# A change to a kernel

A Trainium2 kernel in raw Bass for eight cores. Each change is traced through the code before it is run; then its result is given, and at the end why.

## The reference

~~~python
import math
import jax, jax.numpy as jnp
from jax import lax
import numpy as np
D_MODEL = 1024
BATCH = 1
SEQ = 16384
DEPTH = 1
DEC_BATCH = 2
DEC_SEQ = 8192
PAST_LEN = 128
N_GROUPS = 3
WINDOWS = (128, 512, 2048)
DILATIONS = (1, 4, 16)
HEADS_PER_GROUP = 8
HEAD_DIM = 64
ATTN_WIDTH = HEADS_PER_GROUP * HEAD_DIM
QKV_WIDTH = N_GROUPS * ATTN_WIDTH
CONV_WIDTH = 512
CONV_K = 3
N_BRANCH = 2
IN_WIDTH = 3 * QKV_WIDTH + ATTN_WIDTH + 4 * CONV_WIDTH + N_BRANCH * D_MODEL
RMS_EPS = 1e-6
NEG_BIG = -1e30
kernel_name = "hybrid_dilated_attn_shortconv_encoder"
def _alibi_slopes():
    n = N_GROUPS * HEADS_PER_GROUP
    s = 2.0 ** (-8.0 * np.arange(1, n + 1) / n)
    return jnp.asarray(s.astype(np.float32).reshape(N_GROUPS, HEADS_PER_GROUP))
def _split_points():
    sizes = [QKV_WIDTH, QKV_WIDTH, QKV_WIDTH, ATTN_WIDTH,
             CONV_WIDTH, CONV_WIDTH, CONV_WIDTH, CONV_WIDTH, N_BRANCH * D_MODEL]
    return [int(v) for v in np.cumsum(sizes)[:-1]]
def _rmsnorm(x, g):
    xf = x.astype(jnp.float32)
    y = xf * lax.rsqrt(jnp.mean(xf * xf, axis=-1, keepdims=True) + RMS_EPS) * g.astype(jnp.float32)
    return y.astype(x.dtype)
def _dilated_band_attention(q, k, v, dil, radius, slopes):
    B, S, H, Dh = q.shape
    L = S // dil
    blk = radius
    nb = -(-L // blk)
    Lp = nb * blk
    def to_res(t):
        return t.reshape(B, L, dil, H, Dh).transpose(0, 2, 1, 3, 4)
    qr, kr, vr = to_res(q), to_res(k), to_res(v)
    qb = jnp.pad(qr, ((0, 0), (0, 0), (0, Lp - L), (0, 0), (0, 0))).reshape(B, dil, nb, blk, H, Dh)
    def key_windows(t):
        tp = jnp.pad(t, ((0, 0), (0, 0), (blk, blk + Lp - L), (0, 0), (0, 0)))
        tb = tp.reshape(B, dil, nb + 2, blk, H, Dh)
        return jnp.concatenate([tb[:, :, :-2], tb[:, :, 1:-1], tb[:, :, 2:]], axis=3)
    kw, vw = key_windows(kr), key_windows(vr)
    s = jnp.einsum('brnqhd,brnkhd->brhnqk', qb, kw,
                   preferred_element_type=jnp.float32) * (1.0 / math.sqrt(Dh))
    n_idx = jnp.arange(nb)[:, None, None]
    qpos = n_idx * blk + jnp.arange(blk)[None, :, None]
    kpos = (n_idx - 1) * blk + jnp.arange(3 * blk)[None, None, :]
    rel = jnp.abs(kpos - qpos)
    valid = (rel <= radius) & (kpos >= 0) & (kpos < L)
    dist = (rel * dil).astype(jnp.float32)
    bias = -slopes[:, None, None, None] * dist[None]
    s = jnp.where(valid, s + bias, NEG_BIG)
    m = jnp.max(s, axis=-1, keepdims=True)
    p = jnp.exp(s - m)
    den = jnp.sum(p, axis=-1)
    o = jnp.einsum('brhnqk,brnkhd->brnqhd', p, vw.astype(jnp.float32))
    o = o / jnp.transpose(den, (0, 1, 3, 4, 2))[..., None]
    lse = (m[..., 0] + jnp.log(den)).transpose(0, 1, 3, 4, 2)
    o = o.reshape(B, dil, Lp, H, Dh)[:, :, :L].transpose(0, 2, 1, 3, 4).reshape(B, S, H, Dh)
    lse = lse.reshape(B, dil, Lp, H)[:, :, :L].transpose(0, 2, 1, 3).reshape(B, S, H)
    return o, lse
def _layer(x, norm_g, w_in, b_gate, conv_w, w_attn_out, w_conv_out, w_o):
    B, S, _ = x.shape
    hn = _rmsnorm(x, norm_g)
    proj = jnp.einsum('bsd,de->bse', hn, w_in)
    q, k, v, z_a, hc, gb, gc, z_b, g = jnp.split(proj, _split_points(), axis=-1)
    shp = (B, S, N_GROUPS, HEADS_PER_GROUP, HEAD_DIM)
    q, k, v = q.reshape(shp), k.reshape(shp), v.reshape(shp)
    slopes = _alibi_slopes()
    outs, lses = [], []
    for gi in range(N_GROUPS):
        dil = DILATIONS[gi]
        radius = WINDOWS[gi] // (2 * dil)
        o, l = _dilated_band_attention(q[:, :, gi], k[:, :, gi], v[:, :, gi], dil, radius, slopes[gi])
        outs.append(o)
        lses.append(l)
    wts = jax.nn.softmax(jnp.stack(lses), axis=0)
    attn = jnp.einsum('gbsh,gbshd->bshd', wts, jnp.stack(outs))
    attn = attn.reshape(B, S, ATTN_WIDTH).astype(x.dtype)
    a = jnp.einsum('bsc,cd->bsd', jax.nn.silu(z_a) * attn, w_attn_out)
    u = gc * hc
    up = jnp.pad(u, ((0, 0), (1, 1), (0, 0)))
    conv = conv_w[0] * up[:, :-2] + conv_w[1] * up[:, 1:-1] + conv_w[2] * up[:, 2:]
    c = jnp.einsum('bsc,cd->bsd', jax.nn.silu(z_b) * (gb * conv), w_conv_out)
    gates = jax.nn.sigmoid(g + b_gate)
    g_a, g_c = jnp.split(gates, N_BRANCH, axis=-1)
    merged = g_a * a + g_c * c
    return x + jnp.einsum('bsd,de->bse', merged, w_o)
def setup_inputs(seed: int = 0) -> dict:
    key = jax.random.key(seed)
    ks = jax.random.split(key, 10)
    f32 = jnp.float32
    x_prompt = jax.random.normal(ks[0], (BATCH, SEQ, D_MODEL), f32)
    x_sample = jax.random.normal(ks[1], (DEC_BATCH, DEC_SEQ, D_MODEL), f32)
    norm_g = 1.0 + 0.02 * jax.random.normal(ks[2], (DEPTH, D_MODEL), f32)
    w_in = jax.random.normal(ks[3], (DEPTH, D_MODEL, IN_WIDTH), f32) * D_MODEL ** -0.5
    b_gate = 0.01 * jax.random.normal(ks[4], (DEPTH, N_BRANCH * D_MODEL), f32)
    conv_w = jax.random.normal(ks[5], (DEPTH, CONV_K, CONV_WIDTH), f32) * CONV_K ** -0.5
    w_attn_out = jax.random.normal(ks[6], (DEPTH, ATTN_WIDTH, D_MODEL), f32) * ATTN_WIDTH ** -0.5
    w_conv_out = jax.random.normal(ks[7], (DEPTH, CONV_WIDTH, D_MODEL), f32) * CONV_WIDTH ** -0.5
    w_o = jax.random.normal(ks[8], (DEPTH, D_MODEL, D_MODEL), f32) * D_MODEL ** -0.5
    final_g = 1.0 + 0.02 * jax.random.normal(ks[9], (D_MODEL,), f32)
    return {"x_prompt": x_prompt, "x_sample": x_sample, "norm_g": norm_g, "w_in": w_in,
            "b_gate": b_gate, "conv_w": conv_w, "w_attn_out": w_attn_out,
            "w_conv_out": w_conv_out, "w_o": w_o, "final_g": final_g}
def reference(x_prompt, x_sample, norm_g, w_in, b_gate, conv_w, w_attn_out, w_conv_out, w_o, final_g):
    hp, hs = x_prompt, x_sample
    for l in range(DEPTH):
        hp = _layer(hp, norm_g[l], w_in[l], b_gate[l], conv_w[l], w_attn_out[l], w_conv_out[l], w_o[l])
        hs = _layer(hs, norm_g[l], w_in[l], b_gate[l], conv_w[l], w_attn_out[l], w_conv_out[l], w_o[l])
    y_prompt = _rmsnorm(hp, final_g)
    y_sample = _rmsnorm(hs, final_g)
    return (y_prompt, y_sample)
~~~

## The kernel

This version passes the check below. Parts that the changes do not touch are left out, as marked.

~~~python
import contextlib
import heapq
import numpy as np
import ml_dtypes
import concourse.bass as bass
import concourse.mybir as mybir
from concourse.bass_utils import run_bass_kernel_spmd
F32 = mybir.dt.float32
BF16 = mybir.dt.bfloat16
AF = mybir.ActivationFunctionType
ALU = mybir.AluOpType
NCORES = 8
D = 1024
INW = 9216
TOK_CORE = 4096
# ... lines 16 to 45 stand in the diff
            valid = ad <= 64
            for h in range(8):
                e = np.exp((-sl[g, h] * DIL[g]) * ad.astype(np.float32)).astype(np.float32)
                out[g * 8 + h, :, t * 128:(t + 1) * 128] = np.where(valid, e, 0.0)
    out = out.reshape(3, 4, 2, 128, 256).transpose(1, 3, 0, 2, 4).reshape(4 * 128, 1536)
    return np.ascontiguousarray(out).astype(ml_dtypes.bfloat16)
# ... lines 52 to 58 stand in the diff
class Ref:
    __slots__ = ("a", "cells", "n")
# ... lines 61 to 64 left out
class Buf:
    def __init__(self, space, cell, byte0, ap2d, isz):
        self.space, self.cell, self.byte0, self.isz = space, cell, byte0, isz
        self.t, self.off, self.ps = ap2d.tensor, ap2d.offset, ap2d.ap[0][0]
        self.w = ap2d.ap[1][1]
        self.memo = {}
    def ap(self, col, dims, p0=0, npart=128):
        key = (col, tuple(map(tuple, dims)), p0, npart)
        if key not in self.memo:
# ... lines 74 to 76 left out
            st, n = dims[-1]
# ... lines 78 to 87 left out
    def cols(self, c0, n, p0=0, npart=128):
        return self.ap(c0, [[1, n]], p0, npart)
# ... lines 90 to 93 left out
class Recorder:
# ... lines 95 to 99 left out
    def add(self, engs, fns, cost, reads, writes, dma=None):
        o = Op()
        o.i, o.fns, o.cost, o.dma = len(self.ops), fns, cost, dma
# ... lines 103 to 192 left out
    def assign(self, order, n_sp, n_pool):
# ... lines 194 to 201 left out
        for o in order:
# ... lines 203 to 230 left out
            o.waits = list(best.items())[::-1]
# ... lines 232 to 235 left out
def build_program():
    nc = bass.Bass("TRN2", target_bir_lowering=False)
    R = Recorder()
    xw = nc.dram_tensor("xw", [XROWS, D], F32, kind="ExternalInput")
    wblk = nc.dram_tensor("wblk", [88 * 128, 1024], F32, kind="ExternalInput")
# ... lines 241 to 245 left out
    y_d = nc.dram_tensor("y", [TOK_CORE, D], F32, kind="ExternalOutput")
    ck_d = nc.dram_tensor("ck", [12 * 128, 2048], BF16)
    cv_d = nc.dram_tensor("cv", [12 * 128, 16 * VB_T], BF16)
    NSP, NPOOL = 48, 24
# ... lines 250 to 257 stand in the diff
        cf_t = sb("cf", [128, 64], F32)
        stat_t = sb("stat", [128, 32], F32)
        cbf_t = sb("cbfs", [128, 512], BF16)
        patt_t = sb("patt", [128, 384], BF16)
        ps_t = es.enter_context(nc.psum_tensor("ps", [128, 4096], F32))
        sem = {n: es.enter_context(nc.semaphore("s_" + n)) for n in ("pe", "act", "dve", "pool", "rt")}
# ... lines 264 to 267 left out
        hnT = Buf("hnT", 128, 0, hnT_t[:], 2)
# ... lines 269 to 275 left out
        def yb(kb, nbytes, dt):
            lo = int(kb * 1024)
            assert lo % 32 == 0 and lo + nbytes <= YB, (kb, nbytes)
            a = Y_t[:, lo // 2:(lo + nbytes) // 2]
            if dt == F32:
                a = a.bitcast(F32)
            return Buf("Y", 128, lo, a, 4 if dt == F32 else 2)
        bankv = [Buf("ps", 2048, 2048 * b, ps_t[:, 512 * b:512 * (b + 1)], 4) for b in range(8)]
        bankb = [Buf("ps", 2048, 2048 * b, ps_t[:, 512 * b:512 * (b + 1)].bitcast(BF16), 2) for b in range(8)]
        bank2 = [Buf("ps", 2048, 2048 * b, ps_t[:, 512 * b:512 * (b + 2)], 4) for b in range(7)]
        gattn = yb(0, 16384, BF16)
        gconv = yb(16, 16384, BF16)
        ktV = [yb(32, 8192, BF16), yb(56, 8192, BF16)]
        qtV = [yb(40, 4096, BF16), yb(64, 4096, BF16)]
        vbV = [yb(44, 12288, BF16), yb(68, 12288, BF16)]
        vbF = [yb(44, 12288, F32), yb(68, 12288, F32)]
        accV = yb(80, 16384, F32)
# ... lines 293 to 308 stand in the diff
        woV = yb(72, 16384, BF16)
        gb0 = yb(0, 4096, F32)
        land = [yb(k, 4096, F32) for k in (4, 8, 12, 20, 84, 88, 92, 96, 100)]
        landc = {"i": 0}
        xt0 = land[:4]
        xn0 = [yb(k, 2048, BF16) for k in (24, 26, 30)]
        jk0 = yb(28, 2048, BF16)
# ... lines 316 to 322 stand in the diff
        def c_act(n):
            return 0.17 + n * 0.00084
# ... lines 325 to 339 left out
        def tt(out, a, b, op, fast=False, eng="dve"):
            R.add(eng, [lambda e: e.tensor_tensor(out=out.a, in0=a.a, in1=b.a, op=op)],
                  c_dve2(out.n) if fast else c_dve(out.n), [a, b], [out])
        def stt(out, a, scalar, b, op0, op1, eng="dve"):
            rd = [a, b]
            sc = scalar
            if isinstance(scalar, Ref):
                rd.append(scalar)
                sc = scalar.a
            R.add(eng, [lambda e: e.scalar_tensor_tensor(out=out.a, in0=a.a, scalar=sc, in1=b.a, op0=op0, op1=op1)],
                  c_dve(out.n), rd, [out])
        def ts(eng, out, a, s1, s2, op0, op1=None, cost=None):
            rd = [a]
            sc1 = s1
            if isinstance(s1, Ref):
                rd.append(s1)
                sc1 = s1.a
            kw = {"op1": op1} if op1 is not None else {}
            R.add(eng, [lambda e: e.tensor_scalar(out=out.a, in0=a.a, scalar1=sc1, scalar2=s2, op0=op0, **kw)],
                  cost if cost is not None else c_dve(out.n), rd, [out])
        def copy(out, in_, engs=("act", "dve"), dcost=None):
            if isinstance(engs, str):
                engs = (engs,)
            costs = tuple(c_act(in_.n) if n == "act" else (dcost or c_dve(in_.n)) for n in engs)
            o = R.add(engs, None, costs, [in_], [out])
            def fn(e):
                if o.eng == "act":
                    return e.activation(out=out.a, in_=in_.a, func=AF.Copy)
# ... lines 368 to 374 stand in the diff
                rd[id(m[1])] = m[1]
                rd[id(m[2])] = m[2]
            fns = [(lambda e, m=m: e.matmul(m[0].a, lhsT=m[1].a, rhs=m[2].a, start=m[3], stop=m[4])) for m in mms]
            R.add("pe", fns, sum(mm_cost(m[2].n, m[5]) for m in mms), list(rd.values()), writes)
        fence = {"n": 0}
        def tiled(mms, banks, give=None, take=None):
# ... lines 381 to 393 left out
            R.add("pe", fns, 0.19 + sum(0.0275 if m[2].n == 128 else 0.017 for m in mms), list(rd.values()),
                  [bankv[b].cols(0, 512) for b in banks])
        def transposes(pairs, writes):
            rd = {id(i): i for _, i in pairs}
            fns = [(lambda e, o=o, i=i: e.transpose(out=o.a, in_=i.a, identity=ident.a)) for o, i in pairs]
            R.add("pe", fns, 0.0575 * len(pairs), list(rd.values()) + [ident], writes)
        def dma(q, out, in_, reads, writes, us):
# ... lines 401 to 428 stand in the diff
        def conv_group(h, ct):
            return 1 if (h, ct) == (0, 0) else 24 * h + 12 + ct
        seq = [None] * 48
        for h in range(NHALF):
            for u, (hp, g) in enumerate(UNITS[h]):
                grp = [c + g * 512 + hp * 128 for c in (C_Q, C_K, C_V)]
# ... lines 435 to 445 left out
        def wload(k, js=range(4), after=()):
            if k >= len(seq):
                return
            assert k == wst["i"] - (js[0] > 0)
            wst["i"] = k + 1
            for j, col in enumerate(seq[k]):
                if j not in js:
                    continue
                s = wslot(k, j)
                src = bass.AP(wblk, (col // 128) * 128 * 1024, [[1024, 128], [1, 1024]])
                o = wbf.cols(s * 1024, 1024)
                dma("pool", o.a, src, list(after), [o], 1.7)
        def next_land():
            landc["i"] += 1
            return land[(landc["i"] - 1) % len(land)]
# ... lines 461 to 468 left out
        def w_lhsT(s, kt):
            return wbf.cols(s * 1024 + kt * 128, 128)
# ... lines 471 to 475 left out
        def next_bank(among=None):
            return use_bank(min(among or ring["r"], key=lambda b: (ring["at"][b], b)))
        def proj(bk, s, parts):
            mms = []
            for rhs, out in parts:
                for kt in range(8):
                    mms.append((out, w_lhsT(s, kt), rhs(kt), kt == 0, kt == 7, 128))
            pe(mms, [bankv[bk].cols(0, 512)])
# ... lines 484 to 490 stand in the diff
        R_stat = {"i": 0}
        def rms_stat(src, junk):
            c0 = 2 * (R_stat["i"] % 16)
            R_stat["i"] += 1
            ms, rs = stat.cols(c0, 1), stat.cols(c0 + 1, 1)
            act(junk, src, AF.Square, scale=1.0 / 32, accum=ms)
            mh = cf.cols(CF_MH, 1)
            ts("pool", ms, ms, EPS, None, ALU.add, cost=0.25)
# ... lines 499 to 536 stand in the diff
            if g == 1:
                return 0 if first else 4, [[5 * isz, 4]]
# ... lines 539 to 550 stand in the diff
            else:
                dma("sp", k.a, kd, [rk], [k], 0.15 * n)
                dma("sp", v.a, vd, [rv], [v], 0.2 * n)
        def pieces(h, g, hp, par, k, by_block=()):
            sq, sk, sv = wslot(k, 0), wslot(k, 1), wslot(k, 2)
            by_chunk = [[], [], [], []]
            rest = []
            o0 = own0(h)
            kt_b, vb_b = ktV[par], vbV[par]
            def setup():
# ... lines 561 to 563 left out
                t0 = {0: h, 1: h, 2: 16 * h}[g]
                o = vbF[par].ap(t0 * VB_T // 2 + 32, ones + [[1, 32]])
                R.add("pool", [lambda e: e.memset(o.a, 1.0019378662109375)], 0.3 + 0.001 * o.n, [], [o])
                m0, mdims = tile_dims(g, h == 0, VB_T)
                copy(vb_b.ap(m0 * VB_T + 64, mdims + [[1, 64]]), patt.ap((g if h == 0 else 3 + g) * 64, [[0, nf], [1, 64]]),
# ... lines 569 to 686 stand in the diff
            rest.append(keep)
            return setup, by_chunk, rest
        def flat(h, u, k):
            hp, g = UNITS[h][u]
            s, bc, rest = pieces(h, g, hp, u % 2, k)
            return [s] + [p for c in bc for p in c] + rest
        prc = {"i": 0}
        def group(g, par, es_, c, first):
            def tiles(x):
                if g == 0:
                    n = 4 * c + x
                    return n, n, n + 1
# ... lines 699 to 704 stand in the diff
            def scores():
                mms = []
                for x in range(4):
                    q, lo, hi = tiles(x)
# ... lines 709 to 715 stand in the diff
                for hh in range(2):
                    p = pr.cols(hh * 1024, 1024)
                    act(p, bank2[2 + 2 * hh].cols(0, 1024), AF.Exp, scale=0.125)
                    p4 = pr.ap(hh * 1024, [[256, 4], [1, 256]])
                    tt(p4, p4, etv.ap(es_ * 1536 + (g * 2 + hh) * 256, [[0, 4], [1, 256]]), ALU.mult, fast=True)
            def values(phase):
                mms = []
                for wide in (True, False):
                    for x in range(4):
                        _, lo, hi = tiles(x)
                        for rt in range(2):
                            hh = rt ^ phase
                            t = (1 - rt) if wide else rt
                            c0 = 0 if wide else 64 * rt
                            n = 128 if wide else 64
                            first = wide and x == 0 and phase == 0
                            mms.append((bankv[pv[hh]].cols(x * 128 + c0, n),
                                        vbV[par].cols((lo, hi)[t] * VB_T + 64 * hh, 128, 64 * rt, 64),
                                        pr.cols(hh * 1024 + x * 256 + t * 128 + c0, n, 64 * rt, 64),
                                        first, phase == 1 and not wide and x == 3, 64))
                return mms
            def gather():
# ... lines 738 to 750 stand in the diff
                        tt(av, ov, av, ALU.add)
            return scores, probs, values, gather, pv
# ... lines 753 to 767 left out
        def fin_gate(h, sza, cc, th):
            bk = next_bank()
# ... lines 770 to 790 left out
        def load_et(i, after=()):
            o = etv.cols((i % 2) * 1536, 1536)
            dma("sp", o.a, bass.AP(et_d, (i % 4) * 128 * 1536, [[1536, 128], [1, 1536]]), list(after), [o], 1.25)
# ... lines 794 to 798 left out
        def attention(h, more=()):
            fin = []
            for u in range(12):
# ... lines 802 to 828 left out
                while nxt:
                    nxt.pop(0)()
                if gi == 2 and u < 11:
                    fin = [(lambda cc=cc, hp=hp, k=k2: fin_both(h, hp, wslot(k, 3), cc)) for cc in range(4)]
            wload(k2, (3,))
# ... lines 834 to 840 stand in the diff
            hcs, thb = hcs_[k].cols(0, 512), thb_[k].cols(0, 512)
            bs = [next_bank() for _ in range(4)]
            for b_, j in zip(bs, (0, 1, 3, 2)):
# ... lines 844 to 851 stand in the diff
        def conv_end(h, ct, buf=conv_buf[0]):
            u_, gz, hcs_, _, ca = buf
            s_hc, s_gc = (wslot(conv_group(h, ct), j) for j in range(2))
            cw = [cf.cols(CF_CW + ct * 3 + k, 1) for k in range(3)]
# ... lines 856 to 875 stand in the diff
            ring["r"] = tuple(range(8))
            for ct in range(w, 4):
                R.tag = "conv%d.%d" % (h, ct)
                if ct > w:
                    wload(conv_group(h, ct) + 1)
# ... lines 881 to 887 left out
        def merge(h):
            base = 24 * h + 16
            ring["r"] = tuple(range(8))
            for dt_ in range(8):
                R.tag = "merge%d.%d" % (h, dt_)
                s_ga, s_gc, s_o = (wslot(base + dt_, j) for j in range(3))
                wload(base + dt_ + 1)
# ... lines 895 to 901 stand in the diff
                        o = woV.cols(d_ * 1024, 1024)
                        dma("pool", o.a, bass.AP(wblk, (80 + d_) * 128 * 1024, [[1024, 128], [1, 1024]]), [], [o], 1.7)
                for cc in range(4):
# ... lines 905 to 907 left out
                    bs = [next_bank() for _ in range(4)]
# ... lines 909 to 917 left out
                    stt(tga, tga, 1.0, o_a, ALU.add, ALU.mult)
                    stt(tgc, tgc, 1.0, o_c, ALU.add, ALU.mult)
                    tt(mergedV.cols(cc * 4096 + dt_ * 512, 512), tga, tgc, ALU.add)
        otc = {"i": 0}
        def out_tile(h, p, b0):
# ... lines 923 to 930 stand in the diff
                     d_ == 0, d_ == 7, 128) for d_ in range(8)], [o])
# ... lines 932 to 938 stand in the diff
        g_in, ones = grow.cols(0, 1024, 0, 1), one.cols(0, 128, 0, 1)
        dma("sp", g_in.a, bass.AP(gvec, 0, [[D, 1], [1, D]]), [], [g_in], 0.1)
        dma("sp", ident.a, bass.AP(cbf_d, 384, [[512, 128], [1, 128]]), [], [ident], 0.2)
        R.add("dve", [lambda e: e.memset(ones.a, 1.0)], 0.1, [], [ones])
# ... lines 943 to 948 left out
        def ln_bank():
            bcount["i"] += 1
            return 2 + bcount["i"] % 2
# ... lines 952 to 966 left out
        setup, chunks, rest = pieces(0, 0, 0, 0, 0, by_block=(0, 1))
        setup()
        for c in range(4):
            R.tag = "start%d" % c
            for p in range(4 * c, 4 * c + 4):
                if c > 1:
                    ln_own(p, ln_bank())
            for f in chunks[c]:
# ... lines 975 to 991 stand in the diff
            attention(h, [halo(c) for c in range(4)] if h == 0 else ())
            conv(h)
            merge(h)
            R.tag = "out%d" % h
            load_vec(fgvec, fgV)
# ... lines 997 to 1008 stand in the diff
                    if p >= 4:
                        nxt.pop(0)()
                for f in rest0:
                    f()
# ... lines 1013 to 1026 stand in the diff
        engs = ("pe", "act", "dve", "pool")
        needed = {n: set() for n in engs}
# ... lines 1029 to 1060 left out
            for kind, name in (("sp", "sync"), ("act", "scalar"), ("dve", "vector"), ("pe", "tensor"), ("pool", "gpsimd")):
# ... lines 1062 to 1092 left out
    cw = np.asarray(conv_w, np.float32)[0].reshape(3, 4, 128).transpose(2, 1, 0).reshape(128, 12)
    cbf = np.ascontiguousarray(np.concatenate([_CACHE["pat"], _CACHE["idn"]], axis=1))
    in_maps = []
    for (sid, t0, S) in lay:
# ... lines 1097 to 1114 left out
~~~

## The check

Each version is built for the chip and then run in the instruction-level simulator with its race detector on. The run must end, and the outputs must be finite and agree with the reference within bounds. A version can fail by a data race, a semaphore race, a deadlock, NaN or inf, wrong values, a read of memory that it has not written, or a refusal by the build. The simulator fills memory that was never written with NaN and refuses most reads of bytes that still belong to an earlier tile. The race detector takes semaphore waits and drains, with what follows from them, as order. Queue order serves between TensorE's matmuls and transposes, except in the row-tile case below; on another engine it does not order a compute instruction's write after an earlier compute instruction's read, whatever the distance. It also counts as data races, when nothing orders them, two engines on one PSUM bank and 32-partition quadrant, reads included; two matmuls from different row tiles of one tiling mode into one bank and quadrant; and two Pool instructions in which different Q7 cores both read or both write the same 16 partitions, the cores being counted from each operand's start partition. A wait on an engine's compute instruction covers its earlier compute instructions. Most reads of SBUF or PSUM bytes last written under another tensor's name are refused, padding included.

## Change 1, to the kernel above

~~~diff
--- before.py
+++ after.py
@@ -16,30 +16,22 @@
 NHALF = 2
 NOWN = 2048
 WIN = 4096
+HST = 4352
 XROWS = 6144
 EPS = 1e-6
 DIL = (1, 4, 16)
 VB_T = 192
 C_Q, C_K, C_V, C_ZA, C_HC, C_GB, C_GC, C_ZB, C_G = 0, 1536, 3072, 4608, 5120, 5632, 6144, 6656, 7168
 CF_HB, CF_CW, CF_FL, CF_BG, CF_MH = 0, 16, 28, 32, 48
-R16 = [4 * (p % 4) + p // 4 for p in range(16)]
-SLOT = ({0: 0, 1: 1, 2: 2, 3: 3}, {2: 2, 3: 3, 4: 0, 5: 1})
 def _slopes():
     n = 24
     s = 2.0 ** (-8.0 * np.arange(1, n + 1) / n)
     return s.astype(np.float32).reshape(3, 8)
-def _tile_off(g):
-    idx = np.arange(128)
-    if g == 0:
-        return 16 * (4 * (idx // 64) + idx % 4) + np.array(R16)[idx % 64 // 4]
-    if g == 1:
-        return 4 * (16 * (idx // 64) + idx % 16) + idx % 64 // 16
-    return idx
 def _etab():
     sl = _slopes()
     out = np.zeros((24, 128, 256), np.float32)
+    off = np.arange(128)
     for g in range(3):
-        off = _tile_off(g).astype(np.int64)
         for t, base in enumerate((-64, 64)):
             delta = (off[:, None] + base) - off[None, :]
             ad = np.abs(delta)
@@ -52,7 +44,7 @@
 def _patterns():
     p = np.zeros((128, 6, 64), np.float32)
     for g in range(3):
-        lower = _tile_off(g) < 64
+        lower = np.arange(128) < 64
         p[:, g, :] = lower[:, None]
         p[:, 3 + g, :] = (~lower)[:, None]
     return p.astype(ml_dtypes.bfloat16).reshape(128, 6 * 64)
@@ -250,8 +242,8 @@
     with contextlib.ExitStack() as es:
         def sb(name, shape, dt):
             return es.enter_context(nc.sbuf_tensor(name, shape, dt))
-        YB = 119 * 1024
-        hnT_t = sb("hnT", [128, 8 * WIN], BF16)
+        YB = 115 * 1024
+        hnT_t = sb("hnT", [128, 8 * HST], BF16)
         wbf_t = sb("wbf", [128, 8 * 1024], BF16)
         et_t = sb("et", [128, 2 * 1536], BF16)
         Y_t = sb("Y", [128, YB // 2], BF16)
@@ -293,16 +285,15 @@
         prV = [yb(96 + 4 * i, 4096, BF16) for i in range(2)]
         rscV = [yb(104 + 2 * i, 2048, F32) for i in range(2)]
         thV = [yb(108 + 2 * i, 2048, F32) for i in range(2)]
-        thL = thV + [yb(116.5, 2048, F32), yb(54, 2048, F32)]
-        vtV = yb(112, 5120, BF16)
+        thL = thV + [yb(28, 2048, F32), yb(30, 2048, F32)]
         uV = yb(32, 8320, F32)
         gzV = yb(40.25, 8192, F32)
         hcsV = [yb(48.25 + 2 * i, 2048, F32) for i in range(2)]
-        thbV = [yb(112 + 2 * i, 2048, F32) for i in range(2)]
+        thbV = [yb(112, 2048, F32), yb(52.5, 2048, F32)]
         caV = yb(56, 8192, F32)
         conv_buf = [(uV, gzV, hcsV, thbV, caV),
                     (yb(56, 8320, F32), yb(64.5, 8192, F32), [yb(72.5 + 2 * i, 2048, F32) for i in range(2)],
-                     [yb(76.5, 2048, F32), yb(117, 2048, F32)], yb(104, 8192, F32))]
+                     [yb(76.5, 2048, F32), yb(112, 2048, F32)], yb(104, 8192, F32))]
         mergedV = yb(32, 32768, BF16)
         tgaV = [yb(64 + 4 * i, 2048, F32) for i in range(2)]
         tgcV = [yb(66 + 4 * i, 2048, F32) for i in range(2)]
@@ -316,7 +307,7 @@
         gb1 = yb(88, 4096, F32)
         xt1 = [yb(92 + 4 * i, 4096, F32) for i in range(3)]
         xn1 = [yb(108 + 2 * i, 2048, BF16) for i in range(2)]
-        jk1 = yb(116.5, 2048, BF16)
+        jk1 = yb(112, 2048, BF16)
         fgV = yb(16, 4096, F32)
         jk3 = yb(20, 2048, BF16)
         xt3 = [yb(104, 4096, F32)] + [yb(4 * i, 4096, F32) for i in range(4)]
@@ -368,7 +359,7 @@
                 return e.tensor_copy(out=out.a, in_=in_.a)
             o.fns = [fn]
         def mm_cost(n, k):
-            return max(n, 64) / 2400.0 + 0.0023
+            return 0.062 if k == 16 else max(n, 64) / 2400.0 + 0.0023
         def pe(mms, writes):
             rd = {}
             for m in mms:
@@ -401,28 +392,13 @@
             R.add(q, [lambda e: e.dma_start(out=out, in_=in_)], 0.45 if q == "sp" else 0.6, reads, writes, ("d", us))
         def dram_ref(name, i):
             return Ref(None, frozenset([(name, i)]), 0)
-        def runs(h, i0, n):
-            out = []
-            while n:
-                s = i0 // 64
-                ln = min(64 - i0 % 64, n)
-                pos = SLOT[h][s] * 64 + i0 % 64
-                if out and out[-1][0] + out[-1][1] == pos:
-                    out[-1][1] += ln
-                else:
-                    out.append([pos, ln])
-                i0 += ln
-                n -= ln
-            return out
         def own0(h):
-            return 64 + 128 * h
+            return 1024 + 2048 * h
+        def hc(t):
+            return t if t < WIN else t - WIN
         def own_rhs(h, kt, c):
-            b = kt * WIN + 1024 * c
-            if h == 0:
-                return hnT.ap(b + 64, [[256, 4], [1, 128]])
-            return hnT.ap(b + 192, [[256, 4], [-192, 2], [1, 64]])
-        UNITS = ([(0, 0), (0, 1), (0, 2)] + [(hp, g) for hp in (1, 2, 3) for g in (2, 1, 0)],
-                 [(hp, g) for hp in range(4) for g in (2, 1, 0)])
+            return hnT.cols(kt * HST + hc(own0(h) + 512 * c), 512)
+        UNITS = ([(hp, g) for hp in range(4) for g in range(3)],) * 2
         FIRST_CONV = (1, 0)
         def unit_group(h, u):
             return 24 * h + u + (h == 0 and u > 0)
@@ -484,7 +460,7 @@
         def proj_own(bk, s, h, c, by_block=False):
             if by_block:
                 for j in range(4):
-                    proj(bk, s, [(lambda kt: hnT.cols(kt * WIN + (4 * c + j) * 256 + 64, 128),
+                    proj(bk, s, [(lambda kt: hnT.cols(kt * HST + hc(own0(h) + 512 * c) + 128 * j, 128),
                                   bankv[bk].cols(128 * j, 128))])
                 return
             proj(bk, s, [(lambda kt: own_rhs(h, kt, c), bankv[bk].cols(0, 512))])
@@ -499,38 +475,28 @@
             R.add("pool", [lambda e: e.tensor_tensor(out=rs.a, in0=ms.a, in1=mh.a, op=ALU.pow)], 0.65, [ms, mh], [rs])
             return rs
         lnc = {"i": 0}
-        def ln_tile(loads, dsts, xts, xns, gb, junk, bank):
+        def ln_tok(t, xts, xns, gb, junk, bank):
             i = lnc["i"]
             lnc["i"] += 1
             xt, xn = xts[i % len(xts)], xns[i % len(xns)]
-            for row0, dims, p0, np_ in loads:
-                o = xt.cols(0, 1024, p0, np_)
-                dma("sp", o.a, bass.AP(xw, row0 * D, [[st * D, n] for st, n in dims] + [[1, D]]), [], [o],
-                    1.9 * np_ / 128)
-            x_all, n_all = xt.cols(0, 1024), xn.cols(0, 1024)
-            rs = rms_stat(x_all, junk.cols(0, 1024))
-            stt(n_all, x_all, rs, gb.cols(0, 1024), ALU.mult, ALU.mult)
+            o = xt.cols(0, 1024)
+            dma("sp", o.a, bass.AP(xw, t * D, [[D, 128], [1, D]]), [], [o], 1.9)
+            rs = rms_stat(o, junk.cols(0, 1024))
+            stt(xn.cols(0, 1024), o, rs, gb.cols(0, 1024), ALU.mult, ALU.mult)
             pb = bankb[bank]
             transposes([(pb.cols(kt * 128, 128), xn.cols(kt * 128, 128)) for kt in range(8)], [pb.cols(0, 1024)])
-            for hcol, hd, pcol, pd in dsts:
-                copy(hnT.ap(hcol, [[WIN, 8]] + hd), pb.ap(pcol, [[128, 8]] + pd), dcost=0.69 / len(dsts))
+            for col in [hc(t)] + ([t] if WIN <= t < HST else []):
+                copy(hnT.ap(col, [[HST, 8], [1, 128]]), pb.ap(0, [[128, 8], [1, 128]]), dcost=0.69)
         def load_vec(v, buf):
             o = buf.cols(0, 1024)
             dma("sp", o.a, bass.AP(v, 0, [[0, 128], [1, D]]), [], [o], 1.7)
         def ln_own(p, bank):
-            ln_tile([(16 * 64 + R16[p], [(16, 128)], 0, 128)], [(p * 256 + 64, [[1, 128]], 0, [[1, 128]])],
-                    [next_land()], xn0, gb0, jk0, bank)
-        def ln_span(c, i0s, n, bank):
-            loads = [(16 * i0 + c, [(16, n), (4, 4)], 4 * n * k, 4 * n) for k, i0 in enumerate(i0s)]
-            dsts = [(1024 * c + i0, [[256, 4], [1, n]], 4 * n * k, [[1, 4], [4, n]]) for k, i0 in enumerate(i0s)]
-            ln_tile(loads, dsts, xt0, xn0, gb0, jk0, bank)
-        def ln_h1(seg, pp, bank):
-            p = 2 * pp
-            ln_tile([(1024 * seg + R16[p], [(16, 64)], 0, 64), (1024 * seg + R16[p + 1], [(16, 64)], 64, 64)],
-                    [(p * 256 + SLOT[1][seg] * 64, [[256, 2], [1, 64]], 0, [[64, 2], [1, 64]])],
-                    xt1, xn1, gb1, jk1, bank)
+            ln_tok(1024 + 128 * p, [next_land()], xn0, gb0, jk0, bank)
+        def ln_halo(t, bank):
+            ln_tok(t, xt0, xn0, gb0, jk0, bank)
+        def ln_h1(i, bank):
+            ln_tok(4096 + 128 * i, xt1, xn1, gb1, jk1, bank)
         NFIRST = (1, 4, 16)
-        NKT = (17, 20, 32)
         def tile_dims(g, first, isz):
             if g == 0:
                 return 0 if first else 16, [[isz, 1]]
@@ -539,12 +505,11 @@
             return 0 if first else 16, [[isz, 16]]
         def carry(h, g, hp, par):
             n, row = NFIRST[g], hp * 3 + g
-            kd = bass.AP(ck_d, row * 128 * 2048, [[2048, 128], [128, n], [1, 128]])
+            kd = bass.AP(ck_d, row * 128 * 2048, [[2048, 128], [1, 128 * n]])
             vd = bass.AP(cv_d, row * 128 * 16 * VB_T, [[16 * VB_T, 128], [VB_T, n], [1, VB_T]])
             rk, rv = dram_ref("ck", row), dram_ref("cv", row)
-            t0, kdims = tile_dims(g, h == 1, 128)
-            _, vdims = tile_dims(g, h == 1, VB_T)
-            k, v = ktV[par].ap(t0 * 128, kdims + [[1, 128]]), vbV[par].ap(t0 * VB_T, vdims + [[1, VB_T]])
+            t0, vdims = tile_dims(g, h == 1, VB_T)
+            k, v = ktV[par].cols(0 if h else 2048, 128 * n), vbV[par].ap(t0 * VB_T, vdims + [[1, VB_T]])
             if h == 0:
                 dma("sp", kd, k.a, [k], [rk], 0.15 * n)
                 dma("sp", vd, v.a, [v], [rv], 0.2 * n)
@@ -569,118 +534,79 @@
                      "dve", dcost=0.2 + 0.00027 * 64 * nf)
                 if h == 1:
                     carry(1, g, hp, par)
-            def piece(s, parts, evac):
+            def span(t, n):
+                return lambda kt: hnT.cols(kt * HST + hc(t), n)
+            def keys(t, col):
                 def f():
                     bk = next_bank()
-                    proj(bk, s, parts(bankv[bk]))
-                    copy(*evac(bankv[bk]))
+                    b = bankv[bk].cols(0, 512)
+                    proj(bk, sk, [(span(t, 512), b)])
+                    copy(kt_b.cols(col, 512), b)
                 return f
-            def own(s, c, dst, src):
+            def query(c, cb=False):
                 def f():
                     bk = next_bank()
-                    proj_own(bk, s, h, c, c in by_block)
-                    copy(dst, bankv[bk].ap(*src))
+                    proj_own(bk, sq, h, c, cb)
+                    if g == 0:
+                        dst, src = qtV[par].cols(512 * c, 512), bankv[bk].cols(0, 512)
+                    elif g == 1:
+                        dst = qtV[par].ap(128 * c, [[512, 4], [1, 128]])
+                        src = bankv[bk].ap(0, [[1, 4], [4, 128]])
+                    else:
+                        dst = qtV[par].ap(32 * c, [[128, 16], [1, 32]])
+                        src = bankv[bk].ap(0, [[1, 16], [16, 32]])
+                    copy(dst, src)
                 return f
-            def tr(t0s, cols):
+            def vals(tiles, t0, st, cb=False):
                 def f():
                     bk = next_bank()
-                    pb = bankb[bk]
-                    n = len(t0s)
-                    transposes([(pb.cols(j * 128, 128), vtV.cols(c, 128)) for j, c in enumerate(cols)],
-                               [pb.cols(0, 1024)])
-                    st = t0s[1] - t0s[0] if n > 1 else 1
-                    copy(vb_b.ap(t0s[0] * VB_T, [[VB_T * st, n], [128, 2], [1, 64]]),
-                         pb.ap(0, [[128, n], [64, 2], [1, 64]]), dcost=0.15 + 0.00053 * 128 * n)
+                    bv = bankv[bk]
+                    n = len(tiles)
+                    mms = [(bv.cols(j * 128, 128), hnT.ap(kt * HST + hc(t), [[step_, 128]]), w_lhsT(sv, kt),
+                            kt == 0, kt == 7, step_) for j, (t, step_) in enumerate(tiles) for kt in range(8)]
+                    for i in range(0, 8 * n, 8 if cb else 8 * n):
+                        pe(mms[i:i + (8 if cb else 8 * n)], [bv.cols(0, 512)])
+                    copy(vb_b.ap(t0 * VB_T, [[VB_T * st, n], [128, 2], [1, 64]]),
+                         bv.ap(0, [[128, n], [64, 2], [1, 64]]))
                 return f
-            I4 = (0, [[128, 4], [4, 32], [1, 4]])
-            FLAT = (0, [[1, 512]])
             if g == 2:
-                def keys(half_, c):
-                    (pos, n), = runs(h, o0 - 64 + 128 * half_, 128)
-                    return piece(sk, lambda bv: [(lambda kt: hnT.ap(kt * WIN + 1024 * c + pos, [[256, 4], [1, 128]]),
-                                                  bv.cols(0, 512))],
-                                 lambda bv: (kt_b.cols(half_ * 2048 + c * 512, 512), bv.cols(0, 512)))
-                def vals(half_, c):
+                b0 = o0 - 1024
+                for x in ((0, 1) if h == 0 else (1,)):
+                    for c in range(4):
+                        by_chunk[0].append(keys(b0 + 2048 * x + 512 * c, 2048 * x + 512 * c))
+                        by_chunk[2].append(vals([(b0 + 2048 * x + 4 * c + j, 16) for j in range(4)], 16 * x + 4 * c, 1))
+                by_chunk[1] += [query(c) for c in range(4)]
+            elif g == 1:
+                b0 = o0 - 256
+                for n in range(h, 5):
+                    by_chunk[0].append(keys(b0 + 512 * n, 512 * n))
+                    by_chunk[2].append(vals([(b0 + 512 * n + j, 4) for j in range(4)], n, 5))
+                by_chunk[1] += [query(c) for c in range(4)]
+            else:
+                b0 = o0 - 64
+                def tiles0(ns):
+                    return [(b0 + 128 * n, 1) for n in ns]
+                def edge0():
+                    bk = next_bank()
+                    b = bankv[bk].cols(0, 128)
+                    proj(bk, sk, [(lambda kt: hnT.ap(kt * HST + b0, [[2112, 2], [1, 64]]), b)])
+                    copy(kt_b.ap(0, [[2112, 2], [1, 64]]), bankv[bk].ap(0, [[64, 2], [1, 64]]))
+                def own_keys(c):
                     def f():
                         bk = next_bank()
-                        bv = bankv[bk]
-                        mms = []
-                        (pos, n), = runs(h, o0 - 64 + 128 * half_, 128)
-                        for j in range(4):
-                            for kt in range(8):
-                                mms.append((bv.cols(j * 128, 128), hnT.cols(kt * WIN + (4 * c + j) * 256 + pos, 128),
-                                            w_lhsT(sv, kt), kt == 0, kt == 7, 128))
-                        pe(mms, [bv.cols(0, 512)])
-                        copy(vb_b.ap((half_ * 16 + 4 * c) * VB_T, [[VB_T, 4], [128, 2], [1, 64]]),
-                             bv.ap(0, [[128, 4], [64, 2], [1, 64]]))
+                        proj_own(bk, sk, h, c, c in by_block)
+                        copy(kt_b.cols(64 + 512 * c, 512), bankv[bk].cols(0, 512))
                     return f
                 for c in range(4):
-                    halves = (0, 1) if h == 0 else (1,)
-                    by_chunk[c] += [keys(x, c) for x in halves]
-                    by_chunk[c].append(own(sq, c, qtV[par].cols(c * 512, 512), FLAT))
-                    by_chunk[c] += [vals(x, c) for x in halves]
-            elif g == 1:
-                def q_piece(c):
-                    def parts(bv):
-                        return [(lambda kt, pos=pos, n=n: hnT.ap(kt * WIN + 1024 * c + pos, [[16, n // 16], [256, 4], [1, 16]]),
-                                 bv.cols(256 * j, n * 4)) for j, (pos, n) in enumerate(runs(h, o0, 128))]
-                    return piece(sq, parts, lambda bv: (qtV[par].cols(c * 512, 512), bv.cols(0, 512)))
+                    if h == 0:
+                        by_chunk[c] += [own_keys(c), query(c, c in by_block)]
+                        ns = range(max(4 * c, 1), 4 * c + 4)
+                    else:
+                        by_chunk[c] += [keys(b0 + 128 + 512 * c, 128 + 512 * c), query(c)]
+                        ns = range(4 * c + 1, 4 * c + 5)
+                    by_chunk[c].append(vals(tiles0(ns), ns[0], 1, c in by_block))
                 if h == 0:
-                    def own1(s, c, buf):
-                        return piece(s, lambda bv: [(lambda kt: hnT.ap(kt * WIN + 1024 * c + 64, [[16, 8], [256, 4], [1, 16]]),
-                                                     bv.cols(0, 512))],
-                                     lambda bv: (buf.cols(640 * c + 64, 512), bv.cols(0, 512)))
-                    def edge1(s, buf):
-                        return piece(s, lambda bv: [(lambda kt, side=side: hnT.ap(kt * WIN + 48 + 144 * side, [[256, 16], [1, 16]]),
-                                                     bv.cols(256 * side, 256)) for side in range(2)],
-                                     lambda bv: (buf.ap(0, [[576, 2], [640, 4], [1, 64]]), bv.ap(0, [[256, 2], [64, 4], [1, 64]])))
-                    for c in range(4):
-                        by_chunk[c].append(own1(sv, c, vtV))
-                    rest += [edge1(sv, vtV), edge1(sk, kt_b)]
-                    for c in range(4):
-                        rest += [q_piece(c), own1(sk, c, kt_b),
-                                 tr([5 * c + x for x in range(5)], [640 * c + 128 * x for x in range(5)])]
-                else:
-                    def step1(s, x, buf, col, dims):
-                        def parts(bv):
-                            out = []
-                            for ih in range(2):
-                                (pos, _), = runs(h, o0 - 16 + 32 * x + 16 * ih, 16)
-                                out.append((lambda kt, pos=pos: hnT.ap(kt * WIN + pos, [[256, 16], [1, 16]]),
-                                            bv.ap(64 * ih, [[128, 4], [1, 64]])))
-                            return out
-                        return piece(s, parts, lambda bv: (buf.ap(col, dims), bv.ap(0, [[128, 4], [1, 128]])))
-                    for x in range(1, 5):
-                        rest += [step1(sv, x, vtV, 512 * (x - 1), [[128, 4], [1, 128]]),
-                                 step1(sk, x, kt_b, 128 * x, [[640, 4], [1, 128]])]
-                    for x in range(1, 5):
-                        rest += [q_piece(x - 1), tr([5 * c + x for c in range(4)],
-                                                    [512 * (x - 1) + 128 * c for c in range(4)])]
-            else:
-                def keys0(s, c, buf):
-                    def parts(bv):
-                        out, off = [], 0
-                        for pos, n in runs(h, o0 + 4, 128):
-                            out.append((lambda kt, pos=pos, n=n: hnT.ap(kt * WIN + 1024 * c + pos, [[256, 4], [1, n]]),
-                                        bv.cols(0, 512) if n == 128 else bv.ap(off, [[128, 4], [1, n]])))
-                            off += n
-                        return out
-                    return piece(s, parts, lambda bv: (buf.ap(128 + 16 * c, [[4, 4], [64, 32], [1, 4]]), bv.ap(*I4)))
-                def edge0(s, buf):
-                    return piece(s, lambda bv: [(lambda kt: hnT.ap(kt * WIN + o0 - 4, [[256, 16], [132, 2], [1, 4]]),
-                                                 bv.cols(0, 128))],
-                                 lambda bv: (buf.ap(0, [[4, 16], [33 * 64, 2], [1, 4]]), bv.ap(0, [[8, 16], [4, 2], [1, 4]])))
-                for c in range(4):
-                    for s_, buf in ((sv, vtV), (sk, kt_b)):
-                        if h == 0:
-                            by_chunk[c].append(own(s_, c, buf.ap(64 + 16 * c, [[4, 4], [64, 32], [1, 4]]), I4))
-                        else:
-                            by_chunk[c].append(keys0(s_, c, buf))
-                    by_chunk[c].append(own(sq, c, qtV[par].ap(16 * c, [[4, 4], [64, 32], [1, 4]]), I4))
-                if h == 0:
-                    rest += [edge0(sv, vtV), edge0(sk, kt_b)]
-                t = [h, 6, 12, 17]
-                rest += [tr(list(range(a, b)), [128 * x for x in range(a, b)]) for a, b in zip(t, t[1:])]
+                    rest += [edge0, vals(tiles0((0, 16)), 0, 16)]
             def keep():
                 if h == 0:
                     carry(0, g, hp, par)
@@ -699,6 +625,14 @@
                 if g == 1:
                     return 4 * c + x, 5 * c + x, 5 * c + x + 1
                 return 4 * c + x, 4 * c + x, 16 + 4 * c + x
+            def ktile(c, x, t, hh):
+                if g == 0:
+                    col, st = 128 * (4 * c + x + t), 1
+                elif g == 1:
+                    col, st = 512 * (x + t) + c, 4
+                else:
+                    col, st = 2048 * t + 4 * c + x, 16
+                return ktV[par].ap(col, [[st, 128]], 64 * hh, 64)
             pr = prV[prc["i"] % 2]
             prc["i"] += 1
             pv = []
@@ -709,7 +643,7 @@
                     for t, kt_ in enumerate((lo, hi)):
                         for hh in range(2):
                             mms.append((bankv[2 + 2 * hh + x // 2].cols((x % 2) * 256 + t * 128, 128),
-                                        ktV[par].cols(kt_ * 128, 128, 64 * hh, 64),
+                                        ktile(c, x, t, hh),
                                         qtV[par].cols(q * 128, 128, 64 * hh, 64), True, True, 64))
                 return mms
             def probs():
@@ -738,13 +672,12 @@
                 for hh in range(2):
                     b0 = hh * NOWN
                     if g == 0:
-                        av = accV.ap(b0 + 32 * c, [[4, 8], [128, 16], [1, 4]])
-                        ov = bankv[pv[hh]].ap(0, [[64, 8], [4, 16], [1, 4]])
+                        av, ov = accV.cols(b0 + c * 512, 512), bankv[pv[hh]].cols(0, 512)
                     elif g == 1:
-                        av = accV.ap(b0 + c * 512, [[16, 8], [128, 4], [1, 16]])
-                        ov = bankv[pv[hh]].ap(0, [[64, 8], [16, 4], [1, 16]])
+                        av, ov = accV.ap(b0 + c, [[4, 512]]), bankv[pv[hh]].cols(0, 512)
                     else:
-                        av, ov = accV.cols(b0 + c * 512, 512), bankv[pv[hh]].cols(0, 512)
+                        av = accV.ap(b0 + 4 * c, [[16, 128], [1, 4]])
+                        ov = bankv[pv[hh]].ap(0, [[1, 128], [128, 4]])
                     if first:
                         copy(av, ov)
                     else:
@@ -834,7 +767,6 @@
             step(None)
         cvc = {"i": 0}
         def conv_chunk(h, ct, cc, buf=conv_buf[0], by_block=False):
-            CH = [[128, 4], [1, 128]]
             u_, gz, hcs_, thb_, _ = buf
             k = cvc["i"] % 2
             cvc["i"] += 1
@@ -844,8 +776,7 @@
                 proj_own(b_, wslot(conv_group(h, ct), j), h, cc, by_block)
             b_hc, b_gc, b_zb, b_gb = (bankv[b_].cols(0, 512) for b_ in bs)
             act(hcs, b_hc, AF.Copy)
-            tt(u_.ap(4 * cc * 130 + 1, [[130, 4], [1, 128]]), bankv[bs[1]].ap(0, CH),
-               hcs_[k].ap(0, CH), ALU.mult)
+            tt(u_.cols(1 + 512 * cc, 512), b_gc, hcs, ALU.mult)
             act(thb, b_zb, AF.Tanh, scale=0.5)
             stt(thb, thb, 1.0, b_zb, ALU.add, ALU.mult)
             tt(gz.cols(cc * 512, 512), b_gb, thb, ALU.mult)
@@ -856,20 +787,17 @@
             k = cvc["i"] % 2
             cvc["i"] += 1
             b1, b2 = next_bank(), next_bank()
-            (pa, _), = runs(h, own0(h) + 128, 1)
-            (pb, _), = runs(h, own0(h) - 1, 1)
-            edge = lambda kt: hnT.ap(kt * WIN + pa, [[15 * 256 + pb - pa, 2]])
+            e0, e1 = own0(h) - 1, hc(own0(h) + 2048)
+            edge = lambda kt: hnT.ap(kt * HST + e0, [[e1 - e0, 2]])
             proj(b1, s_hc, [(edge, bankv[b1].cols(0, 2))])
             proj(b2, s_gc, [(edge, bankv[b2].cols(0, 2))])
             hcs = hcs_[k].cols(0, 2)
             act(hcs, bankv[b1].cols(0, 2), AF.Copy)
-            tt(u_.ap(129, [[15 * 130 - 129, 2]]), bankv[b2].cols(0, 2), hcs, ALU.mult)
-            U = lambda r0, nr, c0: u_.ap(r0 * 130 + c0, [[130, nr], [1, 128]])
-            A = lambda r0, nr: ca.ap(r0 * 128, [[128, nr], [1, 128]])
-            ts("dve", A(0, 16), U(0, 16, 1), cw[1], None, ALU.mult, cost=1.29)
-            for dst, src, n, c0, w in ((4, 0, 12, 1, 0), (1, 12, 3, 1, 0), (0, 15, 1, 0, 0),
-                                       (0, 4, 12, 1, 2), (12, 1, 3, 1, 2), (15, 0, 1, 2, 2)):
-                stt(A(dst, n), U(src, n, c0), cw[w], A(dst, n), ALU.mult, ALU.add)
+            tt(u_.ap(0, [[2049, 2]]), bankv[b2].cols(0, 2), hcs, ALU.mult)
+            A = ca.cols(0, NOWN)
+            ts("dve", A, u_.cols(1, NOWN), cw[1], None, ALU.mult, cost=1.29)
+            stt(A, u_.cols(0, NOWN), cw[0], A, ALU.mult, ALU.add)
+            stt(A, u_.cols(2, NOWN), cw[2], A, ALU.mult, ALU.add)
             stt(gconv.cols(ct * NOWN, NOWN), ca.cols(0, NOWN), 0.5, gz.cols(0, NOWN), ALU.mult, ALU.mult)
         def conv(h):
             w = FIRST_CONV[h]
@@ -895,7 +823,7 @@
                 if h == 0:
                     if dt_ == 0:
                         load_vec(gvec, gb1)
-                    ln_h1(4, dt_, next_bank())
+                    ln_h1(dt_, next_bank())
                 if dt_ in (4, 5):
                     for j in range(4):
                         d_ = 4 * (dt_ - 4) + j
@@ -923,8 +851,8 @@
             i = otc["i"]
             otc["i"] += 1
             xt = xt3[i % 5].cols(0, 1024)
-            row0 = 16 * own0(h) + R16[p]
-            dma("sp", xt.a, bass.AP(xw, row0 * D, [[16 * D, 128], [1, D]]), [], [xt], 1.7)
+            row0 = own0(h) + 128 * p
+            dma("sp", xt.a, bass.AP(xw, row0 * D, [[D, 128], [1, D]]), [], [xt], 1.7)
             for nh in range(2):
                 o = bankv[b0 + nh].cols(0, 512)
                 pe([(o, mergedV.cols((p // 4) * 4096 + d_ * 512 + (p % 4) * 128, 128), woV.cols(d_ * 1024 + nh * 512, 512),
@@ -932,7 +860,7 @@
             stt(xt, bank2[b0].cols(0, 1024), 0.5, xt, ALU.mult, ALU.add)
             rs = rms_stat(xt, jk3.cols(0, 1024))
             stt(xt, xt, rs, fgV.cols(0, 1024), ALU.mult, ALU.mult)
-            dma("sp", bass.AP(y_d, (row0 - 1024) * D, [[16 * D, 128], [1, D]]), xt.a, [xt], [dram_ref("y", row0)], 1.7)
+            dma("sp", bass.AP(y_d, (row0 - 1024) * D, [[D, 128], [1, D]]), xt.a, [xt], [dram_ref("y", row0)], 1.7)
         R.tag = "start"
         ring["r"] = (0, 1, 4, 5, 6, 7)
         grow, one = yb(80, 4096, F32), yb(104, 512, F32)
@@ -975,17 +903,18 @@
                 f()
             conv_chunk(0, 0, c, conv_buf[1], c < 2)
         R.tag = "start4"
-        for c in range(4):
-            ln_span(c, (48, 192), 16, ln_bank())
-        load_et(0, [hnT.cols(15 * 256 + 64, 128)])
+        for t in (896, 3072):
+            ln_halo(t, ln_bank())
+        load_et(0, [hnT.cols(1024 + 15 * 128, 128)])
         conv_end(0, 0, conv_buf[1])
         for f in rest:
             f()
-        wload(2, after=[hnT.cols(12 * 256 + 64, 128)])
+        wload(2, after=[hnT.cols(1024 + 12 * 128, 128)])
+        halos = (768, 3200, 640, 3328, 512, 3456, 384, 3584, 256, 3712, 128, 3840, 0, 3968)
         def halo(c):
             def f():
-                for i0s, n in (((0,), 32), ((32, 208), 16), ((224,), 32)):
-                    ln_span(c, i0s, n, next_bank())
+                for t in halos[c::4]:
+                    ln_halo(t, next_bank())
             return f
         for h in range(NHALF):
             ring["r"] = (0, 1, 6, 7)
@@ -997,12 +926,12 @@
             if h == 0:
                 ring["r"] = (0, 1, 4, 5)
                 wload(24 + 1)
-                s0, bc, rest0 = pieces(1, 2, 0, 0, 24)
+                s0, bc, rest0 = pieces(1, 0, 0, 0, 24)
                 nxt = [bc[c][j] for j in range(3) for c in range(4)]
                 for p in range(16):
                     R.tag = "out%d.%d" % (h, p)
                     if p < 8:
-                        ln_h1(5, p, next_bank())
+                        ln_h1(8 + p, next_bank())
                     out_tile(h, p, (2, 6)[p % 2])
                     if p == 12:
                         s0()
@@ -1013,14 +942,6 @@
             else:
                 for p in range(16):
                     out_tile(h, p, 2 * (p % 4))
-        R.tag = "probe"
-        b = bankv[0]
-        lhs = [(1, 128), (4, 128), (16, 128)]
-        mms = [(b.cols(0, 128), hnT.ap(0, [[st, 128]]), hnT.cols(2048, 128), True, True, 128)
-               for st, _ in lhs for _ in range(12)]
-        for dims in ([[1, 512]], [[4, 512]], [[16, 128], [1, 4]], [[1, 4], [16, 128]], [[4, 128], [1, 4]]):
-            mms += [(b.cols(0, 512), hnT.cols(2048, 128), hnT.ap(0, dims), True, True, 128) for _ in range(3)]
-        pe(mms, [b.cols(0, 512)])
         R.tag = ""
         order = R.schedule(400)
         count, dcount = R.assign(order, NSP, NPOOL)
~~~

### Trace

1. The diff, in order.
- Constants: `HST = 4352` added; `R16`, `SLOT`, `_tile_off` removed; `_etab` and `_patterns` use natural offsets.
- `YB` 119 to 115 KiB; `hnT_t` 8*WIN to 8*HST columns.
- `thL`, `thbV`, `conv_buf[1]` and `jk1` move; `vtV` is gone.
- `mm_cost` changes a cost estimate only.
- `runs` is replaced by `own0`, `hc`, and a contiguous `own_rhs`; `UNITS` becomes g = 0, 1, 2 for every hp.
- `ln_tok` replaces `ln_tile`, with a second copy for tokens 4096..4351.
- `carry` uses contiguous K columns.
- `pieces` is rewritten: V is projected directly, with no transposes.
- `ktile` takes strided keys; `gather` scatters into a natural-order `accV`.
- Convolution becomes linear in time; output rows become contiguous; halo order changes; `pieces(1, 0, 0, 0, 24)` replaces g = 2.
- The probe matmuls are removed.

2. Space. `hnT` goes from 65536 to 69632 bytes per partition, +4096. `Y` goes from 121856 to 117760, −4096. The total is that of the passing kernel. The highest moved views end at 114 KiB (`yb(112, 2048...)`), inside 115, and 52.5*1024 = 53760 is a multiple of 32.

3. Do the moved views overwrite live data? `conv_buf[0]` holds u 32..40.125, gz 40.25..48.25, hcs 48.25..52.25, thb 52.5..54.5 and 112..114, ca 56..64: disjoint. `conv_buf[1]` holds 56..64.125, 64.5..72.5, 72.5..76.5, 76.5..78.5, 112..114, ca 104..112: disjoint. The shared 112 slot is written and consumed inside one `conv_chunk`. `thL` at 28..32 lies in `gconv` ct 3 and over `jk0`/`xn0`. ct 3 is written in `conv(h)`, after `attention(h)`. The uses of `thL` are left out, so the exact lifetime is not printed.

4. The ring. Tokens t < 4096 sit at column t, later ones at t − 4096, with 4096..4351 also at columns 4096..4351. Does any span run past what is stored? For h = 1:
- g = 0 keys start at 3136, 3648, 4160, 4672. The second ends at 4159, in the duplicate; the third starts at column 64; the last ends at column 1087.
- g = 0 value tile n = 8 spans 4032..4159, and n = 16 ends at 5183.
- g = 1, b0 = 2816: starts 3328, 3840, 4352, 4864. The second ends at 4351, the last duplicated token exactly. Its strided value tile ends at 3840+3+508 = 4351.
- g = 2: hc(4096) = 0, ending at 15+16*127 = 2047.
- Own chunks 3072, 3584, 4096, 4608 never cross.
The duplicate is written by `for col in [hc(t)] + ([t] if WIN <= t < HST else [])` at t = 4096 and 4224.

5. Half 0. g = 0 keys: `own_keys` fills 64..2111, and `edge0` fills 0..63 and 2112..2175 from tokens 960..1023 and 3072..3135, which `for t in (896, 3072)` loads. Value tiles n = 1..3 use tokens up to 1471; n = 4..7 reach 1983, within chunks 0 and 1; n = 0 and 16 come from `rest`. All 17 tiles are written.

6. g = 1 in half 0 needs tokens 768..3327, while the start now supplies only 896..3199. The missing tiles are 768 and 3200, the first of `halo(0)` and `halo(1)` (`halos[c::4]`). Are they recorded before unit 1's keys? `attention(h, [halo(c)...])` receives them, but the lines consuming `more` and popping `nxt` are left out. The n = 0 key piece needs only 768 and n = 4 needs 3200, so the halo order suits interleaving in unit 0. This is the residual risk, and no printed line decides it.

7. The 14 halo tiles plus the two at the start cover 0..1023 and 3072..4095 fully, so g = 2's tokens 0..4095 all have a writer. `xt0` and `gb0` lie in `gattn`, which is written only once a whole hp is finished, from unit 3 on.

8. Scores and masks. Key tile 0 begins 64 positions before the queries, matching base −64. g = 1 `ktile`: 512*(x+t)+c step 4, last 2048+3+508 = 2559 of the written 2560. g = 2: 2048t+4c+x step 16, last 4095. Queries: g = 1 token residue r, chunk c goes to 512r+128c, tile 4r+c; g = 2 goes to 128r+32c. Both match `tiles`. In `values`, rt = 0 with t = 0 has k ≤ 63, so q ≤ 63 suffices; rt = 1 with t = 1 has q ≥ 64. The narrow halves hold in natural order.

9. V order: `vals` for g = 1 writes tile n+5j, residue j, matching 5c+x. Its matmul puts tokens as stationary columns and 128 channels as output columns, four groups one after another in a bank. The Trainium skill's PSUM page says a `first_mm` clears bits over the bank but not data; each group ends before the next starts, so finished sums stay.

10. `gather`: g = 1 output column 128x+i is token 4*(128x+i)+c, which is `[[4, 512]]` from c. g = 2 is token 16i+4c+x on both sides. The first unit of every hp is g = 0, whose four chunks cover all 512-column ranges. Each `tt` has one PSUM input.

11. `carry`: half 1's windows begin 2048 tokens after half 0's (960/3008, 768/2816, 0/2048), so columns 2048..2048+128n are the right keys. Half 1 writes new keys from 128, 512 and 2048, beside the carried 0..128n. V tiles 16; 4, 9, 14, 19; 16..31 match `tile_dims`.

12. Overlap in the output phase: `nxt` has 12 items at p = 4..15. Keys at p = 4..7 overwrite 32..40 KiB, merged cc 0, used by p = 0..3. Queries at 8..11 overwrite 40..44, cc 1. `s0` follows `out_tile` 12, then values write 44..56, cc 1 and cc 2, already consumed. Key c = 3 at p = 7 needs token 5183, loaded by `ln_h1(8 + p, ...)` at p = 0. `ln_h1` overwrites columns 1024..2047 only after merge has recorded its reads.

13. Convolution: u columns 0 and 2049 get tokens own0−1 and own0+2048; three taps read 0..2047, 1..2048, 2..2049 of 2080. In half 1 the edge step is 1024−3071 = −2047, a new negative innermost step. Could `Buf.ap` miss its cells? Its span arithmetic is left out. Even unrecorded, both columns were read by earlier attention matmuls on the same engine, which had waited for the writers, and nothing rewrites them in half 1. An order loss there does not become a race.

14. Output rows own0+128p map to y 0..2047 and 2048..4095. `mergedV` indexing is natural order. Removing the probe drops only matmuls with no reader.

15. Weighing: no printed line gives a failure. The riskiest new access is g = 1's read of tokens 768..895 and 3200..3327; the halo list places both in the first two closures, though their pop order is unseen. Next is the span to column 4351, closed by the duplicate copy. The forecast is a pass, with an unwritten read as the alternative.

Verdict before the run: it passes the check (chance of passing: 80 in 100).

### Result

The version passed the check. It also gave the right result on a Trainium2 chip.

## Why change 1 passed

A near version gave wrong values:

~~~text
output 0 (1, 16384, 1024): relative error 1.024e-01 (under 2e-2 is asked for); farthest at (0, 913, 366): -0.5950987935066223 for 1.655680775642395
output 1 (2, 8192, 1024): relative error 1.024e-01 (under 2e-2 is asked for); farthest at (1, 784, 692): -0.05480064079165459 for 2.085693120956421
~~~

From that version to this one:

~~~diff
--- before.py
+++ after.py
@@ -399,6 +399,5 @@
         def own_rhs(h, kt, c):
             return hnT.cols(kt * HST + hc(own0(h) + 512 * c), 512)
-        UNITS = ([(0, 0), (0, 1), (0, 2)] + [(hp, g) for hp in (1, 2, 3) for g in (2, 1, 0)],
-                 [(hp, g) for hp in range(4) for g in (2, 1, 0)])
+        UNITS = ([(hp, g) for hp in range(4) for g in range(3)],) * 2
         FIRST_CONV = (1, 0)
         def unit_group(h, u):
@@ -928,6 +927,6 @@
                 ring["r"] = (0, 1, 4, 5)
                 wload(24 + 1)
-                s0, bc, rest0 = pieces(1, 2, 0, 0, 24)
-                nxt = bc[1] + bc[0] + bc[2]
+                s0, bc, rest0 = pieces(1, 0, 0, 0, 24)
+                nxt = [bc[c][j] for j in range(3) for c in range(4)]
                 for p in range(16):
                     R.tag = "out%d.%d" % (h, p)
~~~

The place most likely to break is the output phase of half 0. There `out_tile(h, p, ...)` reads `mergedV` (32 to 64 KiB of `Y`, 8 KiB per cc) while half 1's first unit is projected into `ktV[0]`, `qtV[0]` and `vbV[0]` over the same bytes. `qtV[0]` at 40 to 44 KiB is d_ 0 to 3 of cc 1, which p = 4..7 read.

For g = 0 each `bc[c]` is keys, query, values, so `[bc[c][j] for j in range(3) for c in range(4)]` pops keys at p = 4..7 (over cc 0), queries at 8..11 and values at 12..15. Each lands on consumed bytes.

The near version took g = 2, whose lists go by kind, and popped `bc[1]`, the queries, first. Each g = 2 query writes 32 columns in every one of the 16 query tiles, after `out_tile` 4, 5 and 6 in turn, so tiles 5, 6 and 7 read query data as `mergedV`. They are rows 640 to 1023 of each core's output, and the farthest errors, rows 913 (p = 7) and 784 (p = 6), fall there. The deciding rule comes from the code: the `Recorder` can order only what is recorded, and a later read gets the later write. A version with only one of the two hunks was not run.

The trace in hindsight. The forecast was right. Step 12 decided it: it maps keys, queries and values onto consumed cc blocks, though step 15 ranked other accesses as riskier.

Step 12 is false in "Keys at p = 4..7 overwrite 32..40 KiB": columns 128 to 2175 are 32.25 to 36.25 KiB. It is also false in "values write 44..56": tiles 1 to 16 end at byte 6528, 50.375 KiB. Step 7 is false in "`xt0` and `gb0` lie in `gattn`": the fourth `xt0` is at 20 to 24 KiB, in `gconv` ct 1.

Steps 3, 6 and 13 rested on left-out lines (`thL` uses, halo pop order, `Buf.ap` spans). The pass settles that none of them fails the check.

To carry over. When a prefetch for the next phase writes into a buffer that the current phase still reads, and its list of pieces is regrouped or reordered, replay the pops against the reads and compare byte ranges iteration by iteration. Correct dependency tracking keeps a wrong recorded order wrong.
